# A change to a kernel

A Trainium2 kernel in raw Bass. Each change is traced through the code before it is run; then its result is given, and at the end why.

## The inputs

From the reference program:

~~~python
D_MODEL = 1024
BATCH = 1
SEQ = 256
DEPTH = 1
CHUNK = 64
Q_BLOCK = 128
SB_HEADS = 8
SB_HEAD_DIM = 64
DA_HEADS = 4
DA_HEAD_DIM = 64
SB_WIDTH = SB_HEADS * SB_HEAD_DIM
DA_WIDTH = DA_HEADS * 2 * DA_HEAD_DIM
IN_WIDTH = 3 * SB_WIDTH + 3 * DA_WIDTH
N_BRANCH = 2
ROPE_THETA = 500000.0
ROPE_DIM = DA_HEAD_DIM // 4
D_FF = ((8 * D_MODEL // 3 + 255) // 256) * 256
EPS = 1e-6
NEG_INF = -1e30
DEPTH_2 = 2
N_A = DEPTH_2 // 2
N_B = DEPTH_2 - N_A
RMS_EPS = 1e-6
FOX_HEADS = 16
FOX_HEAD_DIM = D_MODEL // FOX_HEADS
FOX_WIDTH = FOX_HEADS * FOX_HEAD_DIM
MLA_HEADS = 16
MLA_NOPE = 64
MLA_ROPE = 32
MLA_V = 64
KV_RANK = 4 * MLA_V
Q_RANK = 12 * MLA_V
ROPE_THETA_2 = 10000.0
D_FF_2 = ((8 * D_MODEL // 3 + 255) // 256) * 256
_drawn_inputs = setup_inputs
def setup_inputs(seed=0):
    out = dict(first_inputs(seed))
    for name, value in second_inputs(seed + 1).items():
        if name != "x":
            out[name + "_2"] = value
    return out
def setup_inputs(seed=0):
    import zlib
    import numpy as np
    out = dict(_drawn_inputs(seed))
    spreads = {}
    factors = {'g_q': 4.433,
     'g_k': 5.702,
     'lam_q1': 8.0,
     'lam_k2': 2.751,
     'g_sub': 4.644,
     'b_gate': 8.0,
     'g_ffn': 3.568,
     'attn_norm_2': 6.24,
     'ffn_norm_2': 3.477,
     'kv_norm_2': 8.0,
     'ckv_norm_2': 8.0,
     'cq_norm_2': 8.0,
     'final_norm_2': 2.785}
    for name, (base, spread) in spreads.items():
        noise = np.random.default_rng([zlib.crc32(name.encode()), seed]).standard_normal(out[name].shape)
        drawn = base * np.exp(spread * noise) if base else spread * noise
        out[name] = __import__('jax').numpy.asarray(drawn.astype(out[name].dtype))
    for name, factor in factors.items():
        out[name] = (out[name] * factor).astype(out[name].dtype)
    return out
~~~

## The kernel

This version passes the check below. Parts that the changes do not touch are left out, as marked.

~~~python
from contextlib import ExitStack
import numpy as np
import concourse.bass as bass
from concourse import mybir
P = 128
TOK = 256
D = 1024
NC = D // P
DFF = ((8 * D // 3 + 255) // 256) * 256
NG = DFF // 256
SLAB = 1024
SLOTS = 6
# ... lines 13 to 45 left out
C_ROT = 384
C_TRI = 512
C_NEG = 640
# ... lines 49 to 51 left out
C_COS = 1792
C_SIN = 2048
C_COLS = 2304
C_END = 2307
# ... lines 56 to 59 left out
def trunk(nc, xT_d, slab_d, vec_d, con_d, pos_d, out_d):
    f32, f32r, i32 = mybir.dt.float32, mybir.dt.float32r, mybir.dt.int32
    ALU, ACT = mybir.AluOpType, mybir.ActivationFunctionType
    with ExitStack() as ctx:
        def sb(name, shape, dt=f32):
            return ctx.enter_context(nc.sbuf_tensor(name, shape, dt))
        def sem(name):
            return ctx.enter_context(nc.semaphore(name))
# ... lines 68 to 76 left out
        con = sb("con", [P, C_END])
# ... lines 78 to 84 left out
        forget = sb("forget", [P, 96])
# ... lines 86 to 90 left out
        tmp = sb("tmp", [P, 6, TOK])
        small = sb("small", [P, 64])
        bank = [ctx.enter_context(nc.psum_tensor(f"bank{i}", [P, 512], f32)) for i in range(8)]
# ... lines 94 to 121 left out
        ident = span(con, C_ID, P)
        ones = span(con, C_ONES, P)
        eps = span(con, C_COLS, 1)
        lam_sum, lam_exp, neg_lam, g_sub, neg_b = (small[:, 0:2], small[:, 2:4], small[:, 4:5], small[:, 5:6],
                                                   small[:, 48:64])
        s_max, s_neg, s_sum, s_inv = small[:, 8:16], small[:, 16:24], small[:, 24:32], small[:, 32:40]
        in_x = [sem(f"in_x{i}") for i in range(4)]
        in_vec, in_con, in_pos, out_done = (sem(n) for n in ("in_vec", "in_con", "in_pos", "out_done"))
        loaded = [sem(f"loaded{i}") for i in range(SLOTS)]
        hi_made, lo_made, slab_done = sem("hi_made"), sem("lo_made"), sem("slab_done")
        x_ready, ahi_ready, alo_ready = sem("x_ready"), sem("ahi_ready"), sem("alo_ready")
        bhi_ready, b_scaled, blo_ready, plo_ready = (sem(n) for n in ("bhi_ready", "b_scaled", "blo_ready", "plo_ready"))
        sum_done, r_ready, col_done, col_ready = sem("sum_done"), sem("r_ready"), sem("col_done"), sem("col_ready")
        qk_taken, v_taken = sem("qk_taken"), sem("v_taken")
        z_done, z_log, z_sp, z_masked, incl_done, a_exp, a_masked, sbo_done, sbo_hi, sbo_lo = (
# ... lines 137 to 144 stand in the diff
                sem(n) for n in ("ds_done", "ds_taken", "ds_exp", "dp_ready", "dt_done", "dt_taken", "do_done",
                                 "do_taken", "dms_done", "dr_ready", "dn_ready", "do_hi", "do_lo"))
        mix_ready, mhi_ready, mlo_ready = sem("mix_ready"), sem("mhi_ready"), sem("mlo_ready")
        acc_done = sem("acc_done")
        gu_scaled, silu_ready, ff_made, ffhi_ready, fflo_ready = (
            sem(n) for n in ("gu_scaled", "silu_ready", "ff_made", "ffhi_ready", "fflo_ready"))
        wf_ready, wfhi_ready, f_done, f_abs, f_log, f_ready, c_done, pick_ready, chi_ready, decay_ready = (
            sem(n) for n in ("wf_ready", "wfhi_ready", "f_done", "f_abs", "f_log", "f_ready", "c_done", "pick_ready",
                             "chi_ready", "decay_ready"))
        s_done, s_taken, p_exp, p_ready, t_done, t_taken, o_done, o_hi, o_lo = (
            sem(n) for n in ("s_done", "s_taken", "p_exp", "p_ready", "t_done", "t_taken", "o_done", "o_hi", "o_lo"))
        lat_raw, lathi_ready, latlo_ready, latsum_done, latr_ready, latcol_done, latcol_ready = (
            sem(n) for n in ("lat_raw", "lathi_ready", "latlo_ready", "latsum_done", "latr_ready", "latcol_done",
                             "latcol_ready"))
        uq_taken, rq_ready, uk_taken, uv_taken, rope_ready, krope_ready = (
            sem(n) for n in ("uq_taken", "rq_ready", "uk_taken", "uv_taken", "rope_ready", "krope_ready"))
        krope2_ready, fin_made = sem("krope2_ready"), sem("fin_made")
        trig_arg, trig_ready = sem("trig_arg"), sem("trig_ready")
# ... lines 163 to 169 stand in the diff
        def latent(i):
            if i < 6:
                return cq[:, i, :], span(vec, V_CQ + i, 1), cq_hi[:, i, :], cq_lo[:, i, :]
            return ckv[:, i - 6, :], span(vec, V_CKV + i - 6, 1), ckv_hi[:, i - 6, :], ckv_lo[:, i - 6, :]
        def lat_bank(i):
            return half((4, 0, 1, 2)[i % 4], 0)
        def gain(m, c):
            return span(vec, V_GAIN + 8 * m + c, 1)
        def half(b, i):
            return bank[b][:, i * TOK:(i + 1) * TOK]
# ... lines 180 to 185 left out
            return half(QK_BANK[c], 0)
        def soft_bank(g):
            return bank[4 if g < HEADS and g % 2 else 6]
        GATE_BANK = (4, 2)
        def branch(s):
            return s % 4, s // 4
        def branch_bank(s):
# ... lines 193 to 198 stand in the diff
            return half((4, 0, 1, 2)[h % 4], 0)
        def half_heads(x):
            return x.unsqueeze(1).to_broadcast([x.shape[0], HEADS // 2, TOK])
        def add_index(m):
            return 7 * m + (6 if m > 4 else 0)
        outT, gained, squared = chunks(arena, 0, 8), chunks(arena, 2048, 8), chunks(arena, 4096, 8)
        POOL_CHUNKS = (5, 7)
        block = ctx.enter_context(nc.Block())
        @block.sync
        def _(sp):
            for n in range(SLOTS):
# ... lines 210 to 214 left out
                if n == 4:
                    sp.dma_start(con[:, :], con_d).then_inc(in_con, 16)
# ... lines 217 to 240 left out
        def _(pe):
            def mm(out, lhsT, rhs, start):
                return nc.tensor.matmul(out, lhsT, rhs, start=start, stop=True, skip_group_check=True)
            def by_weights(slot, col, out, x_hi, x_lo, start):
                hi, lo = w_hi[:, slot, col:col + P], w_lo[:, slot, col:col + P]
                mm(out, hi, x_hi, start)
                mm(out, hi, x_lo, False)
                return mm(out, lo, x_hi, False)
            def by_tokens(hi, lo, out, x_hi, x_lo, start):
                mm(out, x_hi, hi, start)
                mm(out, x_lo, hi, False)
                return mm(out, x_hi, lo, False)
            def first_column_slabs(n, outs, m):
                pe.wait_ge(lo_made, n + len(outs))
                def product(i, k, low):
                    slot, w = (n + i) % SLOTS, slice(k * P, k * P + P)
                    if low:
                        return mm(outs[i], w_hi[:, slot, w], a_lo[:, k, :], False)
                    mm(outs[i], w_hi[:, slot, w], a_hi[:, k, :], k == 0)
                    mm(outs[i], w_lo[:, slot, w], a_hi[:, k, :], False)
# ... lines 261 to 285 left out
            def last_rows(n, xs, hi_ready, lo_ready, head=4):
# ... lines 287 to 293 left out
                for c in range(head):
# ... lines 295 to 297 left out
                for c in range(head):
                    mm(acc(c), w_hi[:, s1, c * P:c * P + P], x_hi, False)
                    mm(acc(c), w_lo[:, s1, c * P:c * P + P], x_hi, False)
                pe.wait_ge(*lo_ready[1])
                for c in range(head):
                    ended(c, mm(acc(c), w_hi[:, s1, c * P:c * P + P], x_lo, False))
                for c in range(head, NC):
# ... lines 305 to 309 left out
            def norm_sum(m):
                pe.wait_ge(in_con, 16)
                pe.wait_ge(sq_added, add_index(m) + 7)
                mm(half(7, 0), ones, sumsq[:, :], True).then_inc(sum_done, 1)
            def norm_cols(source, ready, count, out, done):
                pe.wait_ge(ready, count)
                for t in range(2):
                    last = mm(out[:, t:t + 1], source[0:1, t * P:(t + 1) * P], con[0:1, C_ONES:C_ONES + 1], True)
                last.then_inc(done, 1)
            def qkv_slab(J, c, n, m):
# ... lines 320 to 330 left out
                if J and c == 4:
                    pe.wait_ge(v_taken, J)
                for k in range(4):
                    w = slice(k * TOK, (k + 1) * TOK)
                    for t in range(2):
                        x = (slice(None), 4 * (c - 4) + k, slice(t * P, t * P + P))
# ... lines 337 to 339 left out
            def sb_scores(c):
# ... lines 341 to 343 left out
                rows = (slice(0, 64), slice(64, 128))
                for e, r in enumerate(rows):
                    mm(bank[6 + e][:, 0:256], sb_k[r, c, 0:P], sb_q[r, c, :], True)
                for e, r in enumerate(rows):
                    mm(bank[6 + e][:, 256:384], sb_k[r, c, P:TOK], sb_q[r, c, P:TOK], False).then_inc(z_done, 1)
            def sb_between(c):
                for e in range(2):
                    b, sp_ = bank[6 + e], soft_p[:, e, :]
                    pe.wait_ge(z_masked, 2 * c + e + 1)
                    mm(b[:, 0:256], con[:, C_TRI:C_TRI + P], sp_[:, 0:256], False)
                    mm(b[:, 128:256], con[:, C_NEG:C_NEG + P], sp_[:, 256:384], False)
                    mm(b[:, 256:384], con[:, C_TRI:C_TRI + P], sp_[:, 256:384], False).then_inc(incl_done, 1)
            def values(v, h, dim, probs, out):
                mm(out[:, 0:TOK], v[:, 0, h * dim:(h + 1) * dim], probs[:, 0:256], True)
                return mm(out[:, P:TOK], v[:, 1, h * dim:(h + 1) * dim], probs[:, 256:384], False)
            def pair_values(v, c, out, done):
                at = [(v[:, :, (2 * c + e) * 64:(2 * c + e + 1) * 64], out[64 * e:64 * e + 64, :]) for e in range(2)]
                for e, (w, o) in enumerate(at):
                    mm(o[:, 0:TOK], w[:, 0, :], soft_t[:, e, 0:256], True)
                for e, (w, o) in enumerate(at):
                    mm(o[:, P:TOK], w[:, 1, :], soft_t[:, e, 256:384], False).then_inc(done, 1)
            def sb_values(c):
                pe.wait_ge(v_taken, 2)
                pe.wait_ge(a_masked, 2 * c + 2)
                if c:
                    pe.wait_ge(sbo_lo, c)
                pair_values(sb_v, c, half(5, 0), sbo_done)
            def da_norm_sum(p):
                pe.wait_ge(pair_sq, p + 1)
# ... lines 373 to 385 stand in the diff
                    pe.wait_ge(ds_taken, h)
                for e in range(2):
                    r = slice(64 * e, 64 * e + 64)
                    mm(bank[6 + e][:, 0:128], da_q[r, h, 0:P], da_k[r, h, 0:P], True)
                    last = mm(bank[6 + e][:, 128:384], da_q[r, h, P:TOK], da_k[r, h, :], False)
                last.then_inc(ds_done, 1)
            def turn(probs, b):
                for i in range(3):
                    last = nc.tensor.transpose(b[:, i * P:(i + 1) * P], probs[:, i * P:(i + 1) * P], ident)
                return last
            def da_turn(h):
# ... lines 397 to 399 left out
                turn(soft_p[:, 0, :], bank[0]).then_inc(dt_done, 1)
            def da_values(h):
                pe.wait_ge(v_taken, 4)
# ... lines 403 to 408 left out
            def da_out_sum(h):
                pe.wait_ge(do_taken, h + 1)
                mm(half(1, 0), ones, sq[:, 0:TOK], True).then_inc(dms_done, 1)
            TILES = ((slice(0, 128), slice(0, P), slice(0, P)), (slice(128, 384), slice(P, TOK), slice(0, TOK)))
            def fox_scores(k):
# ... lines 414 to 417 left out
                heads = [(soft_bank(2 * k + e), 2 * k + e, slice(64 * e, 64 * e + 64)) for e in range(2)]
                for out, of_q, of_k in TILES:
                    for b, g, r in heads:
                        mm(b[:, out], fox_q[r, k, of_q], fox_k[r, k, of_k], out.start == 0)
                for out, of_q, of_k in TILES:
                    for b, g, r in heads:
                        r = slice(r.start, r.start + 48)
                        last = mm(b[:, out], pick[r, g, :], decay[r, of_k], False)
                        if out.start:
                            last.then_inc(s_done, 1)
            def mla_scores(g):
# ... lines 429 to 436 left out
                for out, of_q, of_k in TILES:
                    last = mm(soft_bank(g)[:, out], mla_q[:, h, of_q], mla_k[:, h, of_k], out.start == 0)
                last.then_inc(s_done, 1)
            def turned(g):
# ... lines 441 to 443 left out
                turn(soft_p[:, g % 2, :], bank[7]).then_inc(t_done, 1)
            def outputs(k):
                if k < 8:
                    pe.wait_ge(v_taken, 4 + k // 2 + 1)
# ... lines 448 to 451 left out
            def attend(n):
                for at, steps in ((SB_AT, {3: sb_values, 0: sb_scores, 2: sb_between}),
                                  (DA_AT, {0: da_scores, 2: da_turn, 3: da_values, 4: da_out_sum})):
                    for lag, step in steps.items():
                        if n - lag in at:
                            step(at[n - lag])
# ... lines 458 to 498 left out
            def rows_out(base, xs, hi_ready, lo_ready, free={}, head=4):
# ... lines 500 to 505 left out
                last_rows(base + NC - 2, *([of(NC - 2), of(NC - 1)] for of in (xs, hi_ready, lo_ready)), head)
            for J in range(2):
                for c in range(6):
# ... lines 509 to 512 left out
                    if n == 4:
                        norm_cols(rB, r_ready, 1, bank[7][:, 256:258], col_done)
# ... lines 515 to 517 left out
                    qkv_slab(J, c, n, 0)
                    attend(n)
            for c in range(16):
                n = GATE + c
                if c >= 2:
                    pe.wait_ge(g_taken, c - 1)
                else:
                    pe.wait_ge(qk_taken, 16)
# ... lines 526 to 533 stand in the diff
                if s == 0:
                    pe.wait_ge(sbo_lo, 4)
                    pe.wait_ge(g_taken, 15)
                if s == 1:
                    pe.wait_ge(ds_taken, 4)
                if s == 4:
                    pe.wait_ge(do_lo, 4)
                if s % 4 >= 2:
# ... lines 542 to 549 left out
            rows_out(WOUT, lambda c: (b_hi[:, c, :], b_lo[:, c, :]), lambda c: (mhi_ready, c // 2 + 1),
                     lambda c: (mlo_ready, c // 2 + 1), head=2)
            ffn(0, FFN1)
            for J in range(4, 8):
                for c in range(6):
# ... lines 555 to 558 left out
                    if n == FOX + 2:
                        norm_cols(rB, r_ready, 3, bank[7][:, 256:258], col_done)
                    if n == FOX + 3:
                        pe.wait_ge(wf_ready, 1)
                        pe.wait_ge(col_ready, 2)
                        for k in range(NC):
                            for t in range(2):
                                x = (slice(None), k, slice(t * P, t * P + P))
                                out = bank[7][:, 32 * t:32 * t + 32]
                                mm(out, a_hi[x], wf_split[:, k, :], k == 0 and t == 0)
                                last = mm(out, a_lo[x], wf_split[:, k, :], False)
                        last.then_inc(f_done, 1)
                    if n == FOX + 5:
                        pe.wait_ge(f_ready, 1)
                        for r in (0, 64):
                            out = bank[7][r:r + 16, 256:512]
                            mm(out, forget[:, 64:80], con[:, C_TRIF:C_TRIF + TOK], True)
                            last = mm(out[:, P:TOK], forget[:, 80:96], con[:, C_TRIF:C_TRIF + P], False)
                        last.then_inc(c_done, 1)
                    attend(n)
            rows_out(FOXO, lambda c: (fo_hi[:, c, :], fo_lo[:, c, :]), lambda c: (o_hi, c + 1),
                     lambda c: (o_lo, c + 1), free={0: (qk_taken, 32), 6: (v_taken, 8)})
            ffn(1, FFN2)
            for i in range(9):
# ... lines 583 to 593 left out
                if i == 6:
                    pe.wait_ge(sq_added, add_index(5) - 1)
                    mm(half(7, 0), ones, sumsq[:, :], True).then_inc(latsum_done, 1)
            pe.wait_ge(latlo_ready, 8)
            for e in range(4):
# ... lines 599 to 604 left out
                for k in range(2):
                    for c in range(4):
# ... lines 607 to 609 left out
                        elif c < 2:
                            w, x = slice(512 * k, 512 * k + 512), (slice(None), k, slice(c * P, c * P + P))
                            last = by_tokens(w_hi[:, m % SLOTS, w], w_lo[:, m % SLOTS, w],
                                             bank[banks[c]][:, :], ckv_hi[x], ckv_lo[x], k == 0)
                last.then_inc(slab_done, 1)
                if e == 0:
                    pe.wait_ge(sq_added, add_index(5))
                    pe.wait_ge(latr_ready, 1)
                    mm(half(7, 0), ones, sumsq[:, :], True).then_inc(latsum_done, 1)
                if e == 1:
                    norm_cols(rKV, latr_ready, 2, bank[7][:, 256:258], latcol_done)
# ... lines 621 to 640 left out
            for c in range(NC):
# ... lines 642 to 644 left out
                last = mm(half(7, 0), ones, squared[:, c, :], c == 0)
            last.then_inc(sum_done, 1)
        @block.scalar
        def _(act):
            steps = [0]
            def chain(ins):
                steps[0] += 1
                ins.then_inc(act_step, 1)
                act.wait_ge(act_step, steps[0])
# ... lines 654 to 686 left out
            def v_out(J, v, n):
# ... lines 688 to 690 left out
                for t in range(2):
                    last = nc.scalar.activation(v[:, t, j * TOK:(j + 1) * TOK], half(V_BANK, t), ACT.Copy,
                                                scale=r_col[:, t:t + 1])
                last.then_inc(v_taken, 1)
            def latent_split(i):
                raw, g, hi, _ = latent(i)
                act.wait_ge(lat_raw, i + 1)
                nc.scalar.activation(hi, raw, ACT.Copy, scale=g).then_inc(lathi_ready, 1)
# ... lines 699 to 710 left out
            def sb_exp(c):
                for e in range(2):
                    act.wait_ge(incl_done, 2 * c + e + 1)
                    nc.scalar.activation(soft_t[:, e, :], bank[6 + e][:, 0:384], ACT.Exp).then_inc(a_exp, 1)
# ... lines 715 to 717 left out
            def da_exp(h):
                act.wait_ge(ds_taken, h + 1)
                for e in range(2):
                    for t, cols in enumerate((slice(0, 128), slice(128, 384))):
                        i = 2 * e + t
                        last = nc.scalar.activation(soft_p[:, e, cols], soft_s[:, e, cols], ACT.Exp, scale=0.125,
                                                    bias=s_neg[:, i:i + 1], accum_out=s_sum[:, i:i + 1])
                last.then_inc(ds_exp, 1)
            def da_turned(h):
                act.wait_ge(dt_done, h + 1)
                nc.scalar.activation(soft_t[:, h % 2, :], bank[0][:, 0:384], ACT.Copy).then_inc(dt_taken, 1)
# ... lines 729 to 732 left out
            def da_out_norm(h):
                act.wait_ge(dms_done, h + 1)
                inverse_rms(tmp[:, 4, :], half(1, 0), P).then_inc(dr_ready, 1)
            def da_out(h):
                act.wait_ge(dn_ready, h + 1)
                nc.scalar.activation(ob_hi[:, h, :], tmp[:, 5, :], ACT.Copy).then_inc(do_hi, 1)
            def exps(g):
                act.wait_ge(s_taken, g + 1)
                for t, cols in enumerate((slice(0, 128), slice(128, 384))):
                    i = 2 * (g % 2) + t
                    last = nc.scalar.activation(soft_p[:, g % 2, cols], soft_s[:, g % 2, cols], ACT.Exp,
                                                scale=soft_scale(g), bias=s_neg[:, i:i + 1],
                                                accum_out=s_sum[:, i:i + 1])
                last.then_inc(p_exp, 1)
            def turned(g):
                act.wait_ge(t_done, g + 1)
                nc.scalar.activation(soft_t[:, g % 2, :], bank[7][:, 0:384], ACT.Copy).then_inc(t_taken, 1)
# ... lines 750 to 752 left out
            def attend(n):
                for at, steps_ in ((SB_AT, {3: sb_out, 2: sb_exp, 0: sb_log}),
                                   (DA_AT, {5: da_out, 4: da_out_norm, 3: da_squares, 2: da_turned, 0: da_exp})):
                    for lag, step in steps_.items():
                        if n - lag in at:
                            step(at[n - lag])
# ... lines 759 to 777 left out
            def ffn_round(f, base, i, first=False, last=False):
                for c in range(6):
# ... lines 780 to 792 left out
                    if c in (1, 3):
                        act.wait_ge(ff_made, q + 1)
                        nc.scalar.activation(ff_hi[:, c // 2, :], tmp[:, 4 + c // 2, :], ACT.Copy
# ... lines 796 to 799 left out
            def silu(q, p):
                nc.scalar.activation(tmp[:, 2 + p, :], tmp[:, p, :], ACT.Silu).then_inc(silu_ready, 1)
# ... lines 802 to 814 left out
            for c in range(NC):
                if c % 2 == 0:
                    act.wait_ge(in_x[c // 2], 16)
                nc.scalar.activation(a_hi[:, c, :], xT[:, c, :], ACT.Copy, scale=gain(0, c)).then_inc(ahi_ready, 1)
# ... lines 819 to 826 left out
                if n % 6 == 5:
                    v_out(n // 6, sb_v, n)
                next_hi(n)
            for n in range(DA, GATE):
                if n == DA:
                    act.wait_ge(lam_ready, 1)
                    nc.scalar.activation(lam_exp, lam_sum, ACT.Exp).then_inc(lamx_ready, 1)
                if n % 6 == 5:
# ... lines 835 to 840 stand in the diff
                chain(log1p_exp(x, -1.0))
                nc.scalar.activation(x, x, ACT.Exp, scale=-1.0).then_inc(g_ready, 2)
            for c in range(16):
                n = GATE + c
                if 1 <= c < 5:
                    act.wait_ge(pair_sum, c)
                    if c > 1:
                        act.wait_ge(pair_n, c - 1)
                    inverse_rms(tmp[:, 4:6, :].rearrange("p c t -> p (c t)"), bank[0][:, :], 64
                                ).then_inc(pair_r, 1)
# ... lines 851 to 856 stand in the diff
                attend(n)
            gates_out(14)
            for s in range(8):
                attend(BRANCH + s)
                next_hi(BRANCH + s)
                j, side = branch(s)
                if side:
                    act.wait_ge(mix_ready, j + 1)
# ... lines 865 to 873 left out
            for n in range(FOX, FOXO):
# ... lines 875 to 879 left out
                if n == FOX + 4:
                    act.wait_ge(f_abs, 1)
                    log1p_exp(forget[:, 32:64]).then_inc(f_log, 1)
                if n == FOX + 5:
                    act.wait_ge(c_done, 1)
                    act.wait_ge(pick_ready, 4)
                    for r in (0, 64):
                        last = nc.scalar.activation(decay[r:r + 16, :], bank[7][r:r + 16, 256:512], ACT.Copy)
# ... lines 888 to 895 left out
            for i in range(9):
                n = DQ + i
                if i < 4:
                    for c in (2 * i, 2 * i + 1):
                        nc.scalar.activation(b_hi[:, c, :], xT[:, c, :], ACT.Copy, scale=gain(7, c)
# ... lines 901 to 914 left out
            for e in range(4):
# ... lines 916 to 918 left out
                if e >= 2:
                    act.wait_ge(slab_done, UK + e + 1)
                    act.wait_ge(latcol_ready, 1)
                    for t in range(2):
                        last = nc.scalar.activation(mla_v[:, t, 512 * (e - 2):512 * (e - 1)],
                                                    bank[kv_banks(e)[t]][:, :], ACT.Copy, scale=r_col[:, t:t + 1])
# ... lines 925 to 939 left out
            for c in range(NC):
                nc.scalar.activation(gained[:, c, :], xT[:, c, :], ACT.Copy, scale=gain(6, c)).then_inc(fin_made, 1)
# ... lines 942 to 944 left out
        def _(dve):
            steps = [0]
            def chain(ins):
                steps[0] += 1
                ins.then_inc(dve_step, 1)
                dve.wait_ge(dve_step, steps[0])
            def times(out, a, b):
                return nc.vector.tensor_tensor(out, a, b, ALU.mult)
            def minus_abs(out, x):
                return nc.vector.scalar_tensor_tensor(out, x, -1.0, x, ALU.mult, ALU.min)
# ... lines 955 to 962 left out
            def scaled_lo(out, x, g, hi):
                return nc.vector.scalar_tensor_tensor(out, x, g, hi.bitcast(f32), ALU.mult, ALU.subtract)
# ... lines 965 to 969 left out
            def norm_start(m, last_slab):
# ... lines 971 to 973 left out
                for c in range(NC):
                    if m:
                        acc_ready(m, c, last_slab)
                        nc.vector.tensor_tensor(xT[:, c, :], xT[:, c, :], acc(c), ALU.add).then_inc(x_ready, 1)
# ... lines 978 to 981 left out
            def column(m, count):
                dve.wait_ge(col_done, count)
                nc.vector.tensor_copy(r_col[:, :], bank[7][:, 256:258]).then_inc(col_ready, 1)
            def qk_out(J, c, n):
# ... lines 986 to 994 left out
                else:
                    times((q, k)[of][:, chunk, :], src, rB[:, :]).then_inc(qk_taken, 1)
            def sb_softplus(c):
                for e in range(2):
                    dve.wait_ge(z_log, 2 * c + e + 1)
                    nc.vector.scalar_tensor_tensor(soft_p[:, e, :], bank[6 + e][:, 0:384], 0.0,
                                                   soft_s[:, e, :], ALU.max, ALU.add).then_inc(z_sp, 1)
# ... lines 1002 to 1004 left out
            def masked_max(i, b, mask, s, cols):
                return nc.vector.tensor_tensor_reduce(
                    out=s[:, cols], in0=b[:, cols], in1=con[:, mask + cols.start:mask + cols.stop], scale=1.0,
                    scalar=-3.0e38, op0=ALU.add, op1=ALU.max, accum_out=s_max[:, i:i + 1])
            TILES = (slice(0, 128), slice(128, 384))
            def da_max(h):
# ... lines 1011 to 1013 left out
                for e in range(2):
                    for t, cols in enumerate(TILES):
                        last = masked_max(2 * e + t, bank[6 + e], C_MCHUNK, soft_s[:, e, :], cols)
                chain(last)
                nc.vector.tensor_scalar(s_neg[:, 0:4], s_max[:, 0:4], -0.125, None, ALU.mult).then_inc(ds_taken, 1)
            def da_probs(h):
                dve.wait_ge(ds_exp, h + 1)
                chain(nc.vector.reciprocal(s_inv[:, 0:4], s_sum[:, 0:4]))
                nc.vector.tensor_scalar(s_inv[:, 4:6], s_inv[:, 2:4], neg_lam, None, ALU.mult)
                for t, cols in enumerate(TILES):
                    last = nc.vector.tensor_scalar(soft_p[:, 0, cols], soft_p[:, 0, cols], s_inv[:, t:t + 1], None,
                                                   ALU.mult)
                chain(last)
                for t, cols in enumerate(TILES):
                    last = nc.vector.scalar_tensor_tensor(soft_p[:, 0, cols], soft_p[:, 1, cols],
                                                          s_inv[:, 4 + t:5 + t], soft_p[:, 0, cols], ALU.mult,
                                                          ALU.add)
                last.then_inc(dp_ready, 1)
            def da_out(h):
# ... lines 1033 to 1035 left out
                nc.vector.scalar_tensor_tensor(tmp[:, 5, :], o_raw[:, h % 2, :], g_sub, tmp[:, 4, :], ALU.mult, ALU.mult
                                               ).then_inc(dn_ready, 1)
            def da_out_low(h):
                dve.wait_ge(do_hi, h + 1)
                minus_hi(ob_lo[:, h, :], tmp[:, 5, :], ob_hi[:, h, :]).then_inc(do_lo, 1)
            def maxima(g):
# ... lines 1042 to 1047 left out
                chain(last)
                nc.vector.tensor_scalar(s_neg[:, i:i + 2], s_max[:, i:i + 2], -soft_scale(g), None, ALU.mult
                                        ).then_inc(s_taken, 1)
            def probs(g):
                i = 2 * (g % 2)
                dve.wait_ge(p_exp, g + 1)
                chain(nc.vector.reciprocal(s_inv[:, i:i + 2], s_sum[:, i:i + 2]))
                for t, cols in enumerate(TILES):
                    last = nc.vector.tensor_scalar(soft_p[:, g % 2, cols], soft_p[:, g % 2, cols],
                                                   s_inv[:, i + t:i + t + 1], None, ALU.mult)
# ... lines 1058 to 1062 left out
            def attend_first(n):
                for at, step, lag in ((SB_AT, sb_softplus, 1), (DA_AT, da_out_low, 6)):
                    if n - lag in at:
                        step(at[n - lag])
# ... lines 1067 to 1071 left out
            def attend(n):
                for at, step, lag in ((SB_AT, sb_out, 3), (DA_AT, da_out, 5), (DA_AT, da_probs, 1), (DA_AT, da_max, 0)):
                    if n - lag in at:
                        step(at[n - lag])
# ... lines 1076 to 1094 left out
            def ffn_round(f, base, i, first=False, last=False):
                for c in range(6):
# ... lines 1097 to 1100 left out
                    if c in (0, 2):
# ... lines 1102 to 1104 left out
                        times(tmp[:, p, :], half(4 + 2 * p, 0), rB[:, :]).then_inc(gu_scaled, 1)
                    if c in (1, 3):
                        dve.wait_ge(silu_ready, q + 1)
                        times(tmp[:, p, :], tmp[:, 2 + p, :], rB[:, :]).then_inc(silu_scaled, 1)
                        dve.wait_ge(silu_scaled, q + 1)
                        dve.wait_ge(slab_done, n + 1)
                        times(tmp[:, 4 + p, :], half(5 + 2 * p, 0), tmp[:, p, :]).then_inc(ff_made, 1)
                    if c == 3 and (first or last) or c == 1 and first:
                        dve.wait_ge(ffhi_ready, q + 1)
                        minus_hi(ff_lo[:, p, :], tmp[:, 4 + p, :], ff_hi[:, p, :]).then_inc(fflo_ready, 1)
                    if not first and not last or first and c > 1 or last and c < (4 if f < 2 else LAG):
                        split_lo(n + SLOTS - LAG, (base + c - LAG) % SLOTS)
                    if c == 1 and not first or c == 3 and not (first or last):
                        dve.wait_ge(ffhi_ready, q + 1)
                        minus_hi(ff_lo[:, p, :], tmp[:, 4 + p, :], ff_hi[:, p, :]).then_inc(fflo_ready, 1)
# ... lines 1120 to 1123 left out
                ffn_round(f, base, NG - 1, last=True)
                norm_start(2 * f + 2, base + 6 * NG - 1)
                next_lo(base + 6 * NG - 2)
                next_lo(base + 6 * NG - 1)
            split_lo(0, 0)
            dve.wait_ge(in_vec, 16)
            norm_start(0, None)
            for n in range(1, SLOTS - LAG):
# ... lines 1132 to 1138 stand in the diff
            nc.vector.tensor_scalar(g_sub, span(vec, V_GSUB, 1), 1.0 - LAMBDA_INIT, None, ALU.mult)
            for n in range(DA):
                if n == 2:
                    for c in range(4):
                        qk_out(0, c, c)
                next_lo(n)
                if n == 3:
                    column(0, 1)
                if n >= 6 and n % 6 < 4:
# ... lines 1148 to 1153 stand in the diff
                    dve.wait_ge(lamx_ready, 1)
                    chain(nc.vector.tensor_tensor(neg_lam, lam_exp[:, 1:2], lam_exp[:, 0:1], ALU.subtract))
                    chain(nc.vector.tensor_scalar(neg_lam, neg_lam, -LAMBDA_INIT, None, ALU.add))
                next_lo(n)
                if n % 6 < 4:
                    qk_out(n // 6, n % 6, n)
                attend(n)
            def normed_pair(p):
                x = da_pair(p)
                dve.wait_ge(pair_r, p + 1)
                nc.vector.scalar_tensor_tensor(x, x, span(vec, V_GQ + p % 2, 1),
# ... lines 1165 to 1178 stand in the diff
                next_lo(n)
                if 3 <= c < 7:
                    rotated_pair(c - 3)
                if 1 <= c < 5:
                    normed_pair(c - 1)
                dve.wait_ge(slab_done, n + 1)
                times(gates[:, c, :], half(GATE_BANK[c % 2], 0), rB[:, :]).then_inc(g_taken, 1)
                dve.wait_ge(g_taken, c + 1)
                nc.vector.tensor_scalar(gates[:, c, :], gates[:, c, :], span(vec, V_BGATE + c, 1), -87.0, ALU.add,
# ... lines 1188 to 1193 left out
            for s in range(8):
# ... lines 1195 to 1202 left out
                times(gated, bank[branch_bank(s)][:, :].rearrange("p (c t) -> p c t", t=TOK), gated
                      ).then_inc(branch_taken, 1)
                if side:
                    dve.wait_ge(branch_taken, s + 1)
                    nc.vector.tensor_tensor(gates[:, 2 * j:2 * j + 2, :], gates[:, 2 * j:2 * j + 2, :], gated, ALU.add
# ... lines 1208 to 1211 left out
            r = slice(64, 128)
            ang, turns, arg = soft_p[r, 0, 0:TOK], soft_p[r, 1, 0:TOK], soft_s[r, 0, 0:TOK]
            chain(nc.vector.tensor_copy(arg, pos[r, :]))
            chain(nc.vector.tensor_scalar(ang, arg, con[r, C_COLS + 1:C_COLS + 2], None, ALU.mult))
            chain(nc.vector.tensor_scalar(turns, ang, 0.15915494309189535, 12582912.0, ALU.mult, ALU.add))
            chain(nc.vector.tensor_scalar(turns, turns, -12582912.0, None, ALU.add))
            for part in TWO_PI:
                chain(nc.vector.scalar_tensor_tensor(ang, turns, -part, ang, ALU.mult, ALU.add))
            chain(nc.vector.tensor_scalar(arg, ang, 3.1415925, -3.1415925, ALU.min, ALU.max))
            chain(minus_abs(arg[0:32, :], ang[0:32, :]))
            nc.vector.tensor_scalar(arg[0:32, :], arg[0:32, :], 1.5707964, None, ALU.add).then_inc(trig_arg, 1)
# ... lines 1223 to 1225 left out
            for n in range(FOX, FOXO):
                attend_first(n)
                J, c = 4 + (n - FOX) // 6, (n - FOX) % 6
                if n == FOX + 1:
                    dve.wait_ge(trig_ready, 1)
                    nc.vector.tensor_scalar(trig[r, :], trig[r, :], con[r, C_COLS + 2:C_COLS + 3], None, ALU.mult
# ... lines 1232 to 1239 left out
                if n == FOX + 4:
                    dve.wait_ge(f_done, 1)
                    dve.wait_ge(col_ready, 2)
                    for part in range(2):
                        for t in range(2):
                            out = forget[:, 16 * t:16 * t + 16]
                            last = nc.vector.scalar_tensor_tensor(
                                out, bank[7][:, 32 * t + 16 * part:32 * t + 16 * part + 16], r_col[:, t:t + 1],
                                out if part else span(vec, V_BF, 16), ALU.mult, ALU.add)
                        chain(last)
                    minus_abs(forget[:, 32:64], forget[:, 0:32]).then_inc(f_abs, 1)
                    dve.wait_ge(f_log, 1)
                    nc.vector.scalar_tensor_tensor(forget[:, 64:96], forget[:, 0:32], 0.0, forget[:, 32:64],
                                                   ALU.min, ALU.subtract).then_inc(f_ready, 1)
                if n == FOX + 5:
                    dve.wait_ge(chi_ready, 1)
                    for a in (0, 64):
                        minus_hi(decay[a + 32:a + 48, :], bank[7][a:a + 16, 256:512], decay[a:a + 16, :]
# ... lines 1258 to 1262 left out
            for i in range(9):
# ... lines 1264 to 1270 left out
                for j in {0: (), 1: (0, 1)}.get(i, (i,)):
                    dve.wait_ge(slab_done, DQ + j + 1)
                    dve.wait_ge(r_ready, 5)
                    if j < 8:
                        raw, g, hi, lo = latent(j)
                        times(raw, lat_bank(j), rB[:, :]).then_inc(lat_raw, 1)
# ... lines 1277 to 1280 left out
                    else:
                        b = lat_bank(8)
                        times(k_rope[64:96, :], b[64:96, :], trig[64:96, :])
                        chain(times(tmp[64:96, 0, :], b[96:128, :], trig[96:128, :]))
                        chain(nc.vector.tensor_tensor(k_rope[64:96, :], k_rope[64:96, :], tmp[64:96, 0, :], ALU.add))
                        times(k_rope[64:96, :], k_rope[64:96, :], rB[64:96, :]).then_inc(rope_ready, 1)
                if i == 7:
                    dve.wait_ge(latr_ready, 1)
                    dve.wait_ge(trig_signed, 1)
                    times(rQ[64:128, :], rQ[64:128, :], trig[64:128, :]).then_inc(rq_ready, 1)
                    dve.wait_ge(rq_ready, 1)
            for e in range(4):
# ... lines 1293 to 1295 left out
                if e in (1, 2):
                    dve.wait_ge(slab_done, UK + e)
                    for c in (0, 2):
                        src = bank[kv_banks(e - 1)[c // 2]]
                        for a in (0, 64):
                            h = 8 * (e - 1) + 2 * c + a // 64
                            last = times(mla_k[0:64, h:h + 3:2, :],
                                         src[a:a + 64, :].rearrange("p (c t) -> p c t", t=TOK),
                                         rKV[a:a + 64, :].unsqueeze(1).to_broadcast([64, 2, TOK]))
                    last.then_inc(uk_taken, 1)
                if e == 1:
                    dve.wait_ge(latcol_done, 1)
                    nc.vector.tensor_copy(r_col[:, :], bank[7][:, 256:258]).then_inc(latcol_ready, 1)
            for s in range(12):
# ... lines 1310 to 1314 left out
                for h in range(8 * s // 6, 8 * (s + 1) // 6):
# ... lines 1316 to 1318 left out
                    times(mla_q[:, h, :], uq_out(h), rQ[:, :]).then_inc(uq_taken, 1)
# ... lines 1320 to 1326 left out
            for c in range(NC):
# ... lines 1328 to 1330 left out
                times(outT[:, c, :], gained[:, c, :], rB[:, :]).then_inc(out_ready, 1)
        @block.gpsimd
        def _(pool):
# ... lines 1334 to 1337 left out
            def add_squares(start, count, first):
                pool.wait_ge(sq_first, first)
                for i in range(start, start + count):
# ... lines 1341 to 1343 left out
                    nc.gpsimd.tensor_tensor(sumsq[:, :], sumsq[:, :], sq[:, (i % 2) * TOK:(i % 2 + 1) * TOK],
                                            ALU.add).then_inc(sq_added, 1)
            def kv_low(c):
                pool.wait_ge(x_ready, 8 * 3 + c + 1)
                if c == 5:
                    pool.wait_ge(fflo_ready, 22 * 2)
                nc.gpsimd.tensor_scalar(tmp[:, 5, :], xT[:, c, :], gain(7, c), None, ALU.mult).then_inc(b_scaled, 1)
                pool.wait_ge(b_scaled, c - 4)
                pool.wait_ge(bhi_ready, c + 1)
                nc.gpsimd.tensor_tensor(b_lo[:, c, :], tmp[:, 5, :], b_hi[:, c, :].bitcast(f32), ALU.subtract
# ... lines 1354 to 1359 stand in the diff
                    below(soft_p[:, e, :]).then_inc(z_masked, 1)
                for e in range(2):
                    pool.wait_ge(a_exp, 2 * c + e + 1)
                    below(soft_t[:, e, :]).then_inc(a_masked, 1)
            for m in range(1, 5):
                add_squares(add_index(m), 7, m + 1)
                if m == 1:
                    pool.wait_ge(slab_done, WOUT + NC)
                    nc.gpsimd.memset(decay[:, :].bitcast(f32), 0.0)
                    nc.gpsimd.memset(pick[:, :, :].bitcast(f32), 0.0).then_inc(pick_clear, 1)
                    pool.wait_ge(pick_clear, 1)
                    for a in range(0, P, 32):
                        nc.gpsimd.tensor_copy(
                            pick[a:a + 16, :, :], ident[a:a + 16, a:a + 16].unsqueeze(2).to_broadcast([16, 16, P])
# ... lines 1374 to 1388 left out
            for c in POOL_CHUNKS:
                pool.wait_ge(fin_made, c + 1)
                nc.gpsimd.tensor_tensor(outT[:, c, :], gained[:, c, :], rB[:, :], ALU.mult).then_inc(pout_ready, 1)
def _constants():
    con = np.zeros((P, C_END), np.float32)
    p, f = np.arange(P)[:, None], np.arange(P)[None, :]
    con[:, C_ID:C_ID + P] = p == f
    con[:, C_ONES:C_ONES + P] = 1
    con[:, C_PAIR:C_PAIR + P] = p // 64 == f // 64
    half = ROPE_DIM // 2
    for m in range(P):
        if m % 64 < half:
            con[m + half, C_ROT + m] = -1
        elif m % 64 < ROPE_DIM:
            con[m - half, C_ROT + m] = 1
    con[:, C_TRI:C_TRI + P] = -1.0 * (p >= f)
    con[:, C_NEG:C_NEG + P] = -1
    con[:, C_TRIF:C_TRIF + P] = -8.0 * (p <= f)
    con[:, C_TRIF + P:C_TRIF + TOK] = -8
    for at, seen in ((C_MCHUNK, f // 64 <= p // 64), (C_MCAUSAL, f <= p)):
        for b in (0, 2):
            con[:, at + b * P:at + (b + 1) * P] = np.where(seen, 0, -1e30)
    inv = np.float32(500000.0) ** (-np.arange(0, ROPE_DIM, 2, dtype=np.float32) / np.float32(ROPE_DIM))
    ang = (np.arange(TOK, dtype=np.float32)[None, :] * inv[:, None]).astype(np.float32)
    con[:, C_COS:C_COS + TOK] = 1
    for m in range(P):
        if m % 64 < ROPE_DIM:
            con[m, C_COS:C_COS + TOK] = np.cos(ang[m % half])
            con[m, C_SIN:C_SIN + TOK] = np.sin(ang[m % half])
    con[:, C_COLS] = EPS
    inv = np.float32(10000.0) ** (-np.arange(0, 16, dtype=np.float32) * np.float32(2.0) / np.float32(32))
    con[64:, C_COLS + 1] = np.tile(inv, 4)
    con[64:, C_COLS + 2] = np.repeat([1, 1, -1, 1], 16)
    return con
def _slabs(a):
# ... lines 1424 to 1427 left out
    def qkv(w, at, width, j):
        q, k, v = at + 256 * j, at + width + 256 * j, at + 2 * width + 256 * j
# ... lines 1430 to 1438 left out
    for at in (0, 1536):
        for j in range(2):
            yield from qkv(a["w_in"][0], at, 512, j)
# ... lines 1442 to 1494 left out
~~~

## The check

Each version is built for the chip and then run in the instruction-level simulator with its race detector on. The run must end, and the outputs must be finite and agree with the reference within bounds. A version can fail by a data race, a semaphore race, a deadlock, NaN or inf, wrong values, a read of memory that it has not written, or a refusal by the build. The simulator fills memory that was never written with NaN and refuses most reads of bytes that still belong to an earlier tile.

## Change 1, to the kernel above

~~~diff
--- before.py
+++ after.py
@@ -137,8 +137,9 @@
             sem(n) for n in ("z_done", "z_log", "z_sp", "z_masked", "incl_done", "a_exp", "a_masked",
                              "sbo_done", "sbo_hi", "sbo_lo"))
         g_taken, g_scaled, g_ready, branch_taken = (sem(n) for n in ("g_taken", "g_scaled", "g_ready", "branch_taken"))
-        pair_sq, pair_sum, pair_r, pair_n, rot_done, pair_ready = (
-            sem(n) for n in ("pair_sq", "pair_sum", "pair_r", "pair_n", "rot_done", "pair_ready"))
+        pair_sq, pair_sum, pair_r, pair_n, pair_ready = (
+            sem(n) for n in ("pair_sq", "pair_sum", "pair_r", "pair_n", "pair_ready"))
+        rot_done = [sem(f"rot_done{i}") for i in range(2)]
         lam_ready, lamx_ready, lamc_ready = sem("lam_ready"), sem("lamx_ready"), sem("lamc_ready")
         ds_done, ds_taken, ds_exp, dp_ready, dt_done, dt_taken, do_done, do_taken, dms_done, dr_ready, \
             dn_ready, do_hi, do_lo = (
@@ -163,7 +164,7 @@
         out_ready, pout_ready, fin_squared = sem("out_ready"), sem("pout_ready"), sem("fin_squared")
         sq_made, sq_added, sq_first = sem("sq_made"), sem("sq_added"), sem("sq_first")
         silu_scaled, trig_signed = sem("silu_scaled"), sem("trig_signed")
-        pick_clear = sem("pick_clear")
+        pick_clear, swap_clear, sine_signed = sem("pick_clear"), sem("swap_clear"), sem("sine_signed")
         dve_step, act_step = sem("dve_step"), sem("act_step")
         def soft_scale(g):
             return 0.125 if g < HEADS else 96.0 ** -0.5
@@ -193,6 +194,8 @@
             return 4 + s // 4 + 2 * (s % 2)
         def da_pair(p):
             return span(arena, (3072, 4096)[p % 2] + 2 * TOK * (p // 2), 2 * TOK)
+        def da_swapped(p):
+            return tmp[:, 2 * (p % 2):2 * (p % 2) + 2, :]
         def kv_banks(e):
             return ((0, 1), (2, 3), (5, 6), (0, 1))[e]
         def uq_out(h):
@@ -373,13 +376,6 @@
                 if p:
                     pe.wait_ge(pair_r, p)
                 mm(bank[0][:, :], con[:, C_PAIR:C_PAIR + P], sq[:, :], True).then_inc(pair_sum, 1)
-            def da_rotate(p):
-                pe.wait_ge(pair_n, p + 1)
-                if p:
-                    pe.wait_ge(pair_ready, p)
-                else:
-                    pe.wait_ge(v_taken, 4)
-                mm(bank[3][:, :], con[:, C_ROT:C_ROT + P], da_pair(p), True).then_inc(rot_done, 1)
             def da_scores(h):
                 pe.wait_ge(pair_ready, 4)
                 if h:
@@ -526,8 +522,6 @@
                 column_slab(n, n % SLOTS, half(GATE_BANK[c % 2], 0))
                 if c < 4:
                     da_norm_sum(c)
-                if 2 <= c < 6:
-                    da_rotate(c - 2)
                 attend(n)
             for s in range(8):
                 n, (j, side) = BRANCH + s, branch(s)
@@ -835,6 +829,16 @@
                     v_out(n // 6, da_v, n)
                 next_hi(n)
                 attend(n)
+            def swap_halves(p):
+                act.wait_ge(pair_n, p + 1)
+                if p == 0:
+                    act.wait_ge(swap_clear, 1)
+                if p >= 2:
+                    act.wait_ge(pair_ready, p - 1)
+                x = da_pair(p).rearrange("p (c t) -> p c t", t=TOK)
+                for head in (0, 64):
+                    for to, at in ((head, head + 8), (head + 8, head)):
+                        act.dma_start(da_swapped(p)[to:to + 8, :, :], x[at:at + 8, :, :]).then_inc(rot_done[p % 2], 16)
             def gates_out(c):
                 act.wait_ge(g_scaled, c + 2)
                 x = gates[:, c:c + 2, :]
@@ -851,6 +855,8 @@
                 if c < 4:
                     act.wait_ge(qk_taken, 12 if c < 2 else 16)
                     nc.scalar.activation(sq[:, :], da_pair(c), ACT.Square).then_inc(pair_sq, 1)
+                if 2 <= c < 6:
+                    swap_halves(c - 2)
                 if c and c % 2 == 0:
                     gates_out(c - 2)
                 next_hi(n)
@@ -1132,7 +1138,7 @@
                 split_lo(n, n)
             for e in range(2):
                 q, k = (span(vec, V_LAM + 128 * e + 64 * i, 64) for i in range(2))
-                last = nc.vector.tensor_tensor_reduce(out=forget[:, 0:64] if e else tmp[:, 0, 0:64], in0=q, in1=k, scale=1.0,
+                last = nc.vector.tensor_tensor_reduce(out=forget[:, 0:64] if e else tmp[:, 4, 0:64], in0=q, in1=k, scale=1.0,
                                                       scalar=0.0, op0=ALU.mult, op1=ALU.add,
                                                       accum_out=lam_sum[:, e:e + 1])
             last.then_inc(lam_ready, 1)
@@ -1148,6 +1154,12 @@
                     qk_out(n // 6, n % 6, n)
             dve.wait_ge(wfhi_ready, 1)
             minus_hi(wf_lo, wf, wf_hi).then_inc(wf_ready, 1)
+            sign, sine = small[:, 6:7], con[:, C_SIN:C_SIN + TOK]
+            nc.vector.tensor_tensor_reduce(out=tmp[:, 4, 0:P], in0=con[:, C_ROT:C_ROT + P], in1=con[:, C_NEG:C_NEG + P],
+                                           scale=1.0, scalar=0.0, op0=ALU.mult, op1=ALU.add, accum_out=sign
+                                           ).then_inc(sine_signed, 1)
+            dve.wait_ge(sine_signed, 1)
+            nc.vector.tensor_scalar(sine, sine, sign, None, ALU.mult).then_inc(sine_signed, 1)
             for n in range(DA, GATE):
                 attend_first(n)
                 if n == DA:
@@ -1165,14 +1177,13 @@
                                                tmp[:, 4:6, :].rearrange("p c t -> p (c t)"), ALU.mult, ALU.mult
                                                ).then_inc(pair_n, 1)
             def rotated_pair(p):
-                x, r = da_pair(p), tmp[:, 0:2, :]
-                dve.wait_ge(rot_done, p + 1)
-                for i in range(2):
-                    t = slice(i * TOK, (i + 1) * TOK)
-                    times(r[:, i, :], half(3, i), con[:, C_SIN:C_SIN + TOK])
-                    last = times(x[:, t], x[:, t], con[:, C_COS:C_COS + TOK])
-                chain(last)
-                nc.vector.tensor_tensor(x, x, r.rearrange("p c t -> p (c t)"), ALU.add).then_inc(pair_ready, 1)
+                x, r = da_pair(p).rearrange("p (c t) -> p c t", t=TOK), da_swapped(p)
+                sin, cos = (con[:, at:at + TOK].unsqueeze(1).to_broadcast([P, 2, TOK]) for at in (C_SIN, C_COS))
+                dve.wait_ge(rot_done[p % 2], 64 * (p // 2 + 1))
+                dve.wait_ge(sine_signed, 2)
+                times(r, r, sin)
+                chain(times(x, x, cos))
+                nc.vector.tensor_tensor(x, x, r, ALU.add).then_inc(pair_ready, 1)
             for c in range(16):
                 n = GATE + c
                 attend_first(n)
@@ -1354,6 +1365,7 @@
                                         ).then_inc(plo_ready, 1)
                 pool.wait_ge(plo_ready, c - 4)
             add_squares(0, 7, 1)
+            nc.gpsimd.memset(tmp[:, 0:4, :], 0.0).then_inc(swap_clear, 1)
             for c in range(4):
                 for e in range(2):
                     pool.wait_ge(z_sp, 2 * c + e + 1)
~~~

### Trace

**Step 1, the hunks in order.**
- Semaphores: `rot_done` becomes a list of two; `swap_clear` and `sine_signed` are added.
- `da_swapped(p)` names `tmp[:, 0:2, :]` or `tmp[:, 2:4, :]` by parity.
- PE: `da_rotate` (bank 3, waits on `pair_n`, `pair_ready`, `v_taken`) and its calls go.
- ACT: `swap_halves(p)` issues four DMAs of 8 partitions, called for c = 2..5.
- DVE start: the first lambda product's scratch moves from `tmp[:, 0, 0:64]` to `tmp[:, 4, 0:64]`.
- DVE before the DA loop: a reduce of C_ROT times C_NEG into `small[:, 6:7]`, scratch `tmp[:, 4, 0:P]`, then an in-place scale of the C_SIN columns.
- DVE `rotated_pair` reads `da_swapped(p)` in place of bank 3.
- Pool: memset of `tmp[:, 0:4, :]`.

**Step 2, is the arithmetic the same?** ROPE_DIM is 16, so half is 8. The old matmul gives out[m] = sum over p of ROT[p, m] x[p]. For m = 0 that is -x[8]; for m = 8 it is +x[0]. The DMAs with head 0 copy rows 8..15 to 0..7 and rows 0..7 to 8..15; head 64 repeats this. Row 0 of ROT has one entry, at m = 8, value 1; times -1 the sum is -1. Row 8 has -1 at m = 0, so its sum is +1. Rows 16..63 sum to 0. The signed sine is therefore -sin on rows 0..7 and +sin on rows 8..15, which matches. The other sine rows were 0 and stay 0 (sign of zero aside). Rows 64 and up behave alike because the table uses m % 64.

**Step 3, what do the rows no DMA fills hold?** The product `times(r, r, sin)` covers all 128 partitions. Unwritten rows would hold the NaN fill, and a read of memory that it has not written fails the check. Pool's `memset(tmp[:, 0:4, :], 0.0)` covers both slots, 4 x 256 columns. After the first use they hold 0 times 0, so p = 2 and p = 3 also see finite zeros there. NaN is excluded.

**Step 4, is that memset ordered with the DMAs and DVE?** ACT waits `swap_clear` at 1 before the p = 0 DMAs; p = 1 follows on ACT after that same wait. DVE's reads come after `rot_done`, whose increments come from DMAs issued after ACT's wait, so DVE is ordered behind the memset too. The earlier printed writer of `tmp[:, 0, 0:64]`, the lambda product, would have raced with Pool; it moved to chunk 4. Some SB, normalisation and branch lines are left out, so any use of tmp 0..3 there cannot be read; the printed users of those chunks are in later stages.

**Step 5, con and the sine.** Does DVE touch con before it is loaded? `column(0, 1)` waits `col_done` at 1 during n = 3. PE gives that after `norm_sum`, which has waited `in_con` at 16. The load is a single DMA of the whole tensor, and 16 is its full count. The sign reduce comes after that loop. The scalar operand is the hazard the Trainium skill describes for VectorE: a [P, 1] statistic used by the next op with no semaphore is read stale. Here `dve.wait_ge(sine_signed, 1)` stands between. `rotated_pair` waits `sine_signed` at 2, closing the sine's read-after-write. C_SIN is 2048..2303, clear of C_COLS at 2304; the printed PE reads use other columns.

**Step 6, scratch in tmp chunk 4 and small column 6.** `small` has named ranges 0..5, 8..39 and 48..63; column 6 is free among those shown. ACT writes `tmp[:, 4:6, :]` at c = 1 after `pair_sum` 1, which follows `pair_sq` 1, which follows `qk_taken` 12. That count needs J = 2, produced by DVE in the DA loop after the sign reduce completed. So the writes are ordered. The lambda product and the reduce are both on DVE; between them DVE waits `slab_done` for J = 1, which PE gives after `qk_taken` 1, an increment that DVE makes after the lambda product.

**Step 7, semaphore counts.** Each p adds 4 x 16 = 64.
- p = 0: `rot_done[0]` reaches 64, DVE waits 64.
- p = 1: `rot_done[1]` reaches 64, DVE waits 64.
- p = 2: ACT first waits `pair_ready` 1, given after DVE passed the wait at 64. Then 64 more; DVE waits 64 * (2 // 2 + 1) = 128.
- p = 3: the same on index 1 after `pair_ready` 2.

Can increments of two batches mix, the danger of a shared DMA semaphore? No: on each semaphore the next batch is issued only after the previous wait on it is met, and each wait asks for the full sum of all DMAs issued on that semaphore so far. Partial counts of the four concurrent DMAs cannot reach it.

**Step 8, data hazards around the DMAs.** Source: `act.wait_ge(pair_n, p + 1)` follows `normed_pair(p)`, the writer of x. DVE overwrites x with the cosine product only after `rot_done`, so the DMA reads are finished. Destination: slot 0 at p = 2 needs `rotated_pair(0)` finished reading r; its final add increments `pair_ready` to 1, which ACT waits for. Slot 1 at p = 3 waits 2. Inside `rotated_pair`, the r product is unchained, but `chain(times(x, x, cos))` waits for a later instruction of the same in-order queue; the skill also says one intervening DVE op removes the stale read. Then the add reads both.

**Step 9, can it deadlock?**
- ACT c = 2 waits `pair_n` 1, from DVE c = 1, which needs `pair_r` 1 from ACT c = 1.
- DVE c = 3 waits `rot_done[0]` 64 from ACT c = 2.
- ACT c = 4 waits `pair_n` 3 and `pair_ready` 1, both from DVE c = 3, where `rotated_pair` stands before `normed_pair`.
- ACT c = 5 waits `pair_n` 4 and `pair_ready` 2, from DVE c = 4; DVE c = 4 needs `pair_r` 4 from ACT c = 4 and `rot_done[1]` from ACT c = 3.
- DVE c = 6 needs ACT c = 5.

Each dependency goes to an earlier or same-iteration step already passed. `swap_halves` precedes ACT's `next_hi(n)`, but DVE c - 1 waits for no `slab_done` beyond slab n - 1 and for no `hi_made` beyond slab n + 3, and ACT's `next_hi(n - 1)` has already made that of slab n + 5. No cycle appears. Pool's memset needs only its preceding `add_squares`, an early phase.

**Step 10, waits removed with `da_rotate`.** The PE lost `v_taken` 4, `pair_n` and `pair_ready`. Bank 3 now has no writer here. `da_values` has its own `v_taken` 4 and `da_scores` its own `pair_ready` 4. `da_norm_sum` guards bank 0 with `pair_r` and reads sq after `pair_sq`; ACT overwrites sq only after `pair_sum`. Bank 3's later users come behind the `da_values` wait. Nothing printed leaned on the removed waits.

**Step 11, legality.** ACT may issue plain HWDGE copies. The access patterns are [8, 2, 256] on both sides, with partitions from dim 0 only. The old rotate paired `da_pair` with float32 con in a matmul, and tmp is float32; arena's declaration is left out, but no cast is indicated. The broadcast of con over [P, 2, TOK] is a zero-step read, legal for VectorE. The net three extra semaphores are a small addition.

**Step 12, weighing.** No fault was found. The riskiest new access is the DMA write into a reused tmp slot at p = 2, closed by `act.wait_ge(pair_ready, p - 1)`. The remaining doubt is an unseen user of tmp 2..4 in the left-out lines. The forecast is a pass.

Verdict before the run: it passes the check (chance of passing: 87 in 100).

### Result

The version passed the check. It also gave the right result on a Trainium2 chip.

## Why change 1 passed

A near version failed with a semaphore race:

~~~text
SemaphoreRace: Activation (I-5989) increments semaphore 148:rot_done from 64 to 80 and is not ordered after DVE (I-7399)'s wait for it >= 64, which can be met by Activation (I-5968) (incremented it to 16), Activation (I-5969) (incremented it to 32), Activation (I-5970) (incremented it to 48), Activation (I-5971) (incremented it to 64) and also by Activation (I-5969) (incremented it to 32), Activation (I-5970) (incremented it to 48), Activation (I-5971) (incremented it to 64) and this update: on hardware the wait may pass after either.
~~~

From that version to this one:

~~~diff
--- before.py
+++ after.py
@@ -138,6 +138,7 @@
                              "sbo_done", "sbo_hi", "sbo_lo"))
         g_taken, g_scaled, g_ready, branch_taken = (sem(n) for n in ("g_taken", "g_scaled", "g_ready", "branch_taken"))
-        pair_sq, pair_sum, pair_r, pair_n, rot_done, pair_ready = (
-            sem(n) for n in ("pair_sq", "pair_sum", "pair_r", "pair_n", "rot_done", "pair_ready"))
+        pair_sq, pair_sum, pair_r, pair_n, pair_ready = (
+            sem(n) for n in ("pair_sq", "pair_sum", "pair_r", "pair_n", "pair_ready"))
+        rot_done = [sem(f"rot_done{i}") for i in range(2)]
         lam_ready, lamx_ready, lamc_ready = sem("lam_ready"), sem("lamx_ready"), sem("lamc_ready")
         ds_done, ds_taken, ds_exp, dp_ready, dt_done, dt_taken, do_done, do_taken, dms_done, dr_ready, \
@@ -838,5 +839,5 @@
                 for head in (0, 64):
                     for to, at in ((head, head + 8), (head + 8, head)):
-                        act.dma_start(da_swapped(p)[to:to + 8, :, :], x[at:at + 8, :, :]).then_inc(rot_done, 16)
+                        act.dma_start(da_swapped(p)[to:to + 8, :, :], x[at:at + 8, :, :]).then_inc(rot_done[p % 2], 16)
             def gates_out(c):
                 act.wait_ge(g_scaled, c + 2)
@@ -1179,5 +1180,5 @@
                 x, r = da_pair(p).rearrange("p (c t) -> p c t", t=TOK), da_swapped(p)
                 sin, cos = (con[:, at:at + TOK].unsqueeze(1).to_broadcast([P, 2, TOK]) for at in (C_SIN, C_COS))
-                dve.wait_ge(rot_done, 64 * (p + 1))
+                dve.wait_ge(rot_done[p % 2], 64 * (p // 2 + 1))
                 dve.wait_ge(sine_signed, 2)
                 times(r, r, sin)
~~~

The weakest place is the completion count of the swap DMAs. `swap_halves(p)` issues four DMAs, 64 increments. `swap_halves(1)` waits only for `pair_n` 2, which DVE gives at c = 2, before `rotated_pair(0)` waits at c = 3. Batch 1 can therefore be in flight while DVE waits for batch 0.

With `then_inc(rot_done[p % 2], 16)` the two batches count on separate semaphores. The next batch on semaphore 0 is p = 2. It waits for `pair_ready` 1, which follows DVE's wait at 64, and DVE then asks for 128. Semaphore 1 works likewise through `pair_ready` 2.

The near version had one `rot_done` and `64 * (p + 1)`. Its message says the wait `>= 64` can be met by I-5968 to I-5971, or by I-5969 to I-5971 plus I-5989, which raises the count from 64 to 80. Batch 0 is four DMAs of 16, or 64, so I-5989 is the fifth increment: the first DMA of batch 1. DVE could then multiply rows that I-5968 had not delivered.

The message states the rule. The Trainium skill's DMA page states the same hazard: two DMAs in flight on one semaphore can fill each other's count, so each in-flight slot needs its own. The passing version was right on the chip; the near version has no chip run shown.

The trace in hindsight. The forecast was right. Step 7 decided it: it asked whether increments of two batches can mix and closed that with the `pair_ready` waits and the counts 64 and 128, which recount correctly. Step 12 ranks the reused tmp slot as the riskiest access, while the near version broke at the count of step 7. Step 10's "Bank 3's later users come behind the `da_values` wait" rests on left-out lines, as do step 4's tmp users and step 11's dtype of arena. The pass settles these doubts for the checker, and the chip run gave the right result.

To carry over. When a matmul is replaced by DMAs double-buffered over two slots, check whether batch p + 1 can be issued before the consumer's wait for batch p. If it can, and its increments are not ordered after those of batch p either, a wait for batch p's count alone needs the two on separate semaphores, with each slot's reuse ordered after the previous wait on its own semaphore.
